# A change to a kernel

A Trainium2 kernel in raw Bass. Each change is traced through the code before it is run; then its result is given, and at the end why.

## The inputs

From the reference program:

~~~python
D_MODEL = 1024
BATCH = 1
SEQ = 1024
DEPTH = 1
DEC_BATCH = 8
DEC_SEQ = 8
PAST_LEN = 512
PAGE_SIZE = 128
DA_HEADS = 4
DA_HD = 64
DA_VD = 2 * DA_HD
DA_WIDTH = DA_HEADS * DA_VD
DA_QK = DA_HEADS * 2 * DA_HD
RW_HEADS = 8
RW_HD = 64
RW_WIDTH = RW_HEADS * RW_HD
RW_W_RANK = 64
RW_A_RANK = 64
RW_G_RANK = 128
RW_PROJ = 3 * RW_WIDTH + RW_W_RANK + RW_A_RANK + RW_G_RANK
RW_GN_EPS = 64e-5
MIX_WIDTH = DA_WIDTH + RW_WIDTH
IN_PROJ = 2 * DA_QK + DA_WIDTH + RW_PROJ
PEER_HEADS = 8
PEER_NKEYS = 128
PEER_EXPERTS = PEER_NKEYS * PEER_NKEYS
PEER_KD = 128
PEER_TOPK = 16
PEER_CHUNK = 128
ROPE_THETA = 10000.0
Q_BLOCK = 128
NORM_EPS = 1e-6
NEG_INF = -1e30
kernel_name = 'hybrid_diffattn_rwkv7_peer_step'
~~~

The reference program's inputs, by name, type and shape:

~~~text
x_prompt: float32 [1, 1024, 1024]
x_sample: float32 [8, 8, 1024]
cache_k: float32 [1, 40, 128, 4, 128]
cache_v: float32 [1, 40, 128, 4, 128]
state_wkv: float32 [1, 8, 8, 64, 64]
state_shift: float32 [1, 8, 1792]
page_table: int32 [8, 4]
attn_norm: float32 [1, 1024]
w_in: float32 [1, 1024, 3328]
w_out: float32 [1, 1024, 1024]
da_lambda_q1: float32 [1, 64]
da_lambda_k1: float32 [1, 64]
da_lambda_q2: float32 [1, 64]
da_lambda_k2: float32 [1, 64]
da_subln: float32 [1, 128]
rw_mu: float32 [1, 1792]
rw_w0: float32 [1, 512]
rw_w_up: float32 [1, 64, 512]
rw_a0: float32 [1, 512]
rw_a_up: float32 [1, 64, 512]
rw_g_up: float32 [1, 128, 512]
rw_k_k: float32 [1, 512]
rw_k_a: float32 [1, 512]
rw_r_k: float32 [1, 8, 64]
rw_ln_w: float32 [1, 512]
rw_ln_b: float32 [1, 512]
ffn_norm: float32 [1, 1024]
peer_wq: float32 [1, 1024, 2048]
peer_sub_keys: float32 [1, 8, 2, 128, 128]
peer_u: float32 [1, 16384, 1024]
peer_v: float32 [1, 16384, 1024]
final_norm: float32 [1024]
~~~

## The kernel

This version passes the check below. Parts that the changes do not touch are left out, as marked.

~~~python
from contextlib import ExitStack
import numpy as np
import concourse.bass as bass
from concourse import mybir
F32 = mybir.dt.float32
U32 = mybir.dt.uint32
I32 = mybir.dt.int32
ALU = mybir.AluOpType
ACT = mybir.ActivationFunctionType
AX_X = mybir.AxisListType.X
P = 128
D = 1024
KD = D // P
SEQ = 1024
PT = SEQ // P
NT = PT + 1
# ... lines 17 to 22 left out
H = 4
HD = 64
VD = 128
QK = H * 2 * HD
RH = 8
# ... lines 28 to 30 left out
IN = 2 * QK + H * VD + RP
# ... lines 32 to 36 left out
PH = 8
NK = 128
# ... lines 39 to 41 left out
    def __init__(self, eng, sem, start=0, carrier=None, first=0):
        self.eng, self.sem, self.n, self.carrier = eng, sem, start + first, carrier
# ... lines 44 to 49 left out
class Mem:
    def __init__(self, nc, ctx, tag):
        self.nc, self.ctx, self.tag, self.sems = nc, ctx, tag, []
    def sb(self, name, shape, dt=F32):
        return self.ctx.enter_context(self.nc.sbuf_tensor(f"{self.tag}_{name}", shape, dt))
    def ps(self, name, shape, dt=F32):
        return self.ctx.enter_context(self.nc.psum_tensor(f"{self.tag}_{name}", shape, dt))
    def sem(self, name, from_zero=False):
        sem = self.nc.alloc_semaphore(f"{self.tag}_{name}")
        if not from_zero:
            self.sems.append(sem)
        return sem
    def prime(self):
        engines = (self.nc.sync, self.nc.gpsimd, self.nc.tensor, self.nc.scalar, self.nc.vector)
        for n, s in enumerate(self.sems):
            engines[n % 5].sem_inc(s, ONE)
        self.nc.all_engine_barrier()
# ... lines 67 to 78 left out
LAST = NT - 1
NBUF = 8
NZ = 4
QW = 2 * NK
# ... lines 83 to 87 left out
LEVELS = 6
SLEVELS = 3
KEYS = PAST + ST
IG = 512
NG = (IN + IG - 1) // IG
NQ, NV = 2 * QK // IG, (2 * QK + H * VD) // IG
CW = 2 * QW
NC = PH * QW // CW
MOST = 4
NU = NG * NT
PASSES = ((0,), (1, 2, 3, 4), (5, 6, 7, 8))
UNITS = tuple((t, n) for tiles in PASSES for n in range(NG) for t in tiles)
def turns_after(g):
    t, n = UNITS[g]
    if g < NG - 1:
        return [(g // 2 + 1, g % 2)]
# ... lines 104 to 134 stand in the diff
        return arg[1] - arg[0]
    if stage == "at":
# ... lines 137 to 145 stand in the diff
    spent, at = [0.0] * len(streams), [0] * len(streams)
    order = []
# ... lines 148 to 154 left out
    for t, items in enumerate(DURING):
        costs = costs_of(items)
# ... lines 157 to 167 left out
    return P if t < LAST else SROWS
# ... lines 169 to 175 stand in the diff
    LO_TANH, LO_READY, KK_SQUARED, LO_COPIED, KK_ROOT, G_COPIED, ZA_TANH, LW_READY, E_READY = range(1, 1 + NA)
# ... lines 177 to 183 left out
    def run(slot, stage):
# ... lines 185 to 195 left out
        for n in range(TOTAL):
# ... lines 197 to 200 left out
            if t < LAST:
                for _ in range(plan[n]):
                    next(front)
                for _ in range(topk_pulls(t, k)):
                    next(choice)
        if next(front, "end") != "end":
# ... lines 207 to 213 stand in the diff
        return UNITS.index((t, NG - 1))
    def rotated_of(units):
        return sum(1 for _, n in UNITS[:units] if n < NQ)
    def copied_of(units):
        return sum(1 for _, n in UNITS[:units] if n >= NQ)
    def cols_of(n):
        return min(IG, IN - n * IG)
    hn_rows = nc.dram_tensor("scratch_hn_rows", (ROWS, D), F32, kind="Internal").ap()
# ... lines 222 to 227 stand in the diff
        st = m.sb("st", [P, 24])
# ... lines 229 to 241 left out
        scores = m.sb("scores", [P, PH, QW])
# ... lines 243 to 284 left out
        hst = m.sb("hst", [P, 4, H])
# ... lines 286 to 299 stand in the diff
        y = m.sb("y", [P, 4, QUART])
        mix = m.sb("mix", [P, D])
        with ExitStack() as early:
# ... lines 303 to 308 stand in the diff
            sstate = e.sb("sstate", [P, NPAIR, SB, RD])
# ... lines 310 to 317 left out
        with ExitStack() as early:
# ... lines 319 to 321 left out
                p = Mem(nc, inner, "tm").sb("p", [P, RP])
# ... lines 323 to 327 left out
            with ExitStack() as inner:
                i_ = Mem(nc, inner, "tm")
                X = i_.sb("X", [P, RH, CH])
                R_ = i_.sb("R", [P, W])
                SA = i_.sb("SA", [P, W])
# ... lines 333 to 340 left out
            qT = e.sb("qT", [P, H, P])
# ... lines 342 to 364 left out
        with ExitStack() as early:
            e = Mem(nc, early, "op")
            op_mT = e.sb("mT", [P, KD, P])
# ... lines 368 to 378 stand in the diff
            g = e.sb("g", [P, W])
# ... lines 380 to 405 left out
        with ExitStack() as early:
            e = Mem(nc, early, "at")
            sprob = e.sb("sprob", [P, KEYS])
# ... lines 409 to 418 stand in the diff
        psO = m.ps("psO", [P, 4, QUART])
        psH = m.ps("psH", [P, 512])
        psW = m.ps("psW", [P, 512])
        B = m.ps("B", [P, 4, 512])
        def sems(tag, names):
            return {n: m.sem(f"{tag}_{n}") for n in names.split()}
# ... lines 425 to 434 left out
        ip = sems("ip", "summed squared scaled turned xT done rotated copied split mu_in shift_in shifted shift_stored zero_in")
        ip_rope_in = [m.sem(f"ip_rope_in{i}") for i in range(MOST)]
# ... lines 437 to 442 stand in the diff
        at = sems("at", """k_in q_in v_in lam_dots lam_exp turned copied scored
            max_ready exp_done A_ready A_turned AT_ready pv_done o_copied o_squared o_sums o_root o_ready
            page_in pidx_ready sconst_in kp_turned kp_copied ATs_done ATs_copied pickw_ready oT_copied""")
        kp_in = [m.sem(f"at_kp_in{i}") for i in range(2)]
        vp_in = [m.sem(f"at_vp_in{i}") for i in range(2)]
# ... lines 448 to 456 stand in the diff
            return [ap[bass.ds(t * P, 32 * n), x * QUART:(x + 1) * QUART].rearrange("(g r) c -> r g c", r=32)
# ... lines 458 to 463 left out
        def _(sp):
            def project_stored(units):
# ... lines 466 to 474 stand in the diff
            def load_rope(t):
                sp.dma_start(ip_rope[:, t % MOST], T["rope"][rows(t), :, :]).then_inc(ip_rope_in[t % MOST], 16)
            def store_unit(g):
# ... lines 478 to 486 left out
                sp.dma_start(T["v_all"][rows(t), :] if n < NV else T["p_all"][rows(t), at_],
                             ip_o[:, g % 2, 0, 0:cn]).then_inc(ip_stored[g % 2], 16)
                if n >= NV:
                    sp.wait_ge(ip["split"], split_of(g + 1))
# ... lines 491 to 496 stand in the diff
# ... lines 497 to 504 left out
                    if 1 <= i <= len(IP):
                        kind, g, q_ = IP[i - 1]
# ... lines 507 to 512 stand in the diff
                            store_unit(g)
# ... lines 514 to 519 stand in the diff
                            if g + 2 < MOST:
                                load_rope(g + 2)
                    if i == IP_FIRST + 2:
                        sp.wait_ge(at["lam_dots"], 1)
                        sp.wait_ge(ip["shift_stored"], 16)
# ... lines 525 to 530 stand in the diff
                if t < LAST:
                    sp.dma_start(p[:], kept_rows[rows(t), :]).then_inc(s["p_in"], 16)
                    sp.dma_start(ps[:], moved_rows[t * P:t * P + P, :]).then_inc(s["p_in"], 16)
                else:
                    sp.dma_start(p[0:R], kept_rows[SEQ:SEQ + R, :]).then_inc(s["p_in"], 16)
                    for b in range(SB):
                        sp.dma_start(ps[b * ST + 1:(b + 1) * ST, :],
                                     moved_rows[1 + SEQ + b * ST:SEQ + (b + 1) * ST, :]).then_inc(s["p_in"], 16)
                    sp.dma_start(ps[0:R:ST, :], moved_shift).then_inc(s["p_in"], 16)
                    for dst, n in ((sstate, "state"), (seq_of, "seq_of"), (seq_row, "seq_row"), (cum, "cum_s"), (tot, "tot_s"),
# ... lines 541 to 555 stand in the diff
# ... lines 556 to 573 left out
            def attend_sample():
# ... lines 575 to 590 left out
                for k in range(5):
# ... lines 592 to 603 stand in the diff
                        if t == LAST:
                            load_w_out(0)
# ... lines 606 to 636 stand in the diff
            def load_hn(t):
                R = rows_of(t)
                sp.wait_ge(op["hn_stored"], 16 * (t + 1))
                if t:
                    sp.wait_ge(f["hnR_done"], 2 * NJ * t)
                sp.dma_start(hn[0:R, :], hn_rows[rows(t, R), :]).then_inc(f["hn_in"], 16)
# ... lines 643 to 657 left out
            def slot(n):
# ... lines 659 to 665 stand in the diff
# ... lines 666 to 677 left out
        def _(pool):
# ... lines 679 to 685 left out
            def constants():
# ... lines 687 to 693 left out
# ... lines 694 to 699 stand in the diff
# ... lines 700 to 707 left out
            def project(part):
                for i in range(*part):
                    if i == 0:
                        pool.wait_ge(set_up, 7)
# ... lines 712 to 718 stand in the diff
# ... lines 719 to 764 left out
        def _(pe):
            pe.wait_ge(first_in, 16 * FIRST_IN)
            def project(part):
                for i in range(*part):
# ... lines 769 to 776 left out
                    if kind == "unit":
                        t, n = UNITS[g]
# ... lines 779 to 795 stand in the diff
# ... lines 796 to 803 left out
            def mix_in_time(t):
                if t == 0:
                    pe.wait_ge(tm_const_in, 16 * TM_CONSTS_IN)
                for t in (t,):
# ... lines 808 to 814 stand in the diff
                                last = nc.tensor.transpose(B[:, 0, n * P:n * P + R], lo[0:R, n * P:(n + 1) * P], ident[0:R, 0:R])
# ... lines 816 to 860 left out
                        if 27 <= k < 47 and lv < NL:
# ... lines 862 to 865 left out
                            if (k - 27) % 4 == 2:
                                pe.wait_ge(s["x_copied"], (LEVELS - 1) * t + lv)
                                for h in range(RH):
                                    for cc in range(G):
# ... lines 870 to 873 left out
# ... lines 874 to 905 stand in the diff
                                    nc.tensor.matmul(B[cp, 1, hc], AK[cp, h, 1, :], v_of(h), start=bool(smp and h % 2),
# ... lines 907 to 913 stand in the diff
# ... lines 914 to 1045 left out
            def project_out(t):
                R = rows_of(t)
                for k in range(OP_STEPS):
# ... lines 1049 to 1055 left out
                    if 6 <= k < 14:
# ... lines 1057 to 1065 stand in the diff
                    if k == 17:
                        pe.wait_ge(op["hn_ready"], t + 1)
                        for n in range(KD):
                            last = nc.tensor.transpose(B[:, n // 4, n % 4 * P:n % 4 * P + R], op_hn[0:R, n * P:(n + 1) * P],
# ... lines 1070 to 1098 stand in the diff
                    if k == TOPK_STEPS - 3:
# ... lines 1100 to 1155 left out
        def _(act):
            act.wait_ge(set_up, 7)
            def project(part):
                for i in range(*part):
                    kind, g, q_ = IP[i - 1] if 1 <= i <= len(IP) else ("end", 0, 0)
                    if kind == "turn" and q_ == 1:
# ... lines 1162 to 1165 left out
                        nc.scalar.activation(ip_r[:, 1, g:g + 1], ip_r[:, 0, g:g + 1], ACT.Sqrt, bias=eps[:, 0:1],
                                             scale=1.0 / D).then_inc(ip["squared"], 1)
                    if kind == "unit" and q_ == 1 and UNITS[g][1] >= NQ:
                        t, n = UNITS[g]
# ... lines 1170 to 1187 stand in the diff
                            nc.scalar.activation(lo[0:R, 64:128], ps[0:R, 3 * W + 64:3 * W + 128], ACT.Copy)
# ... lines 1189 to 1220 left out
                        if k in (20, 21):
                            for n in ((0, 1) if k == 20 else (2, 3)):
                                dst = (qrT, bkT)[n // 2][:, n % 2, :, 0:R]
                                act.wait_ge(s["turned"], 4 * t + n + 1)
                                nc.scalar.activation(dst, B[:, (n + 1) % 4, :].rearrange("p (n t) -> p n t", n=NPAIR)[:, :, 0:R],
                                                     ACT.Copy).then_inc(s["copied"], 1)
                        lv = (k - 27) // 4 + 1
                        if 27 <= k < 47 and lv < NL and (k - 27) % 4 == 1:
# ... lines 1229 to 1235 stand in the diff
                            if kc == 1:
                                act.wait_ge(s["r_done"], u + 1)
# ... lines 1238 to 1316 left out
            def project_out(t):
                R = rows_of(t)
                for k in range(OP_STEPS):
# ... lines 1320 to 1332 left out
                    if k == 18:
                        for half in range(2):
                            act.wait_ge(op["hn_turned"], 2 * t + half + 1)
# ... lines 1336 to 1354 stand in the diff
                for k in range(TOPK_STEPS):
# ... lines 1356 to 1416 left out
        def _(dve):
# ... lines 1418 to 1441 left out
            def scale_rope(t):
# ... lines 1443 to 1446 left out
                nc.vector.tensor_scalar(rope, rope, ip_r[:, 2, t:t + 1], None, ALU.mult).then_inc(ip["scaled"], 1)
# ... lines 1448 to 1454 stand in the diff
                dve.wait_ge(ip["scaled"], UNITS[g][0] + 1)
# ... lines 1456 to 1473 left out
            def project(part):
                for i in range(*part):
                    if 1 <= i <= len(IP):
# ... lines 1477 to 1479 left out
                        if kind == "unit" and q_ == 1 and UNITS[g][1] < NQ:
# ... lines 1481 to 1486 stand in the diff
                            scale_rope(g)
                    if i == IP_FIRST:
                        dve.wait_ge(ip["shift_in"], 16)
                        dve.wait_ge(ip["mu_in"], 16)
# ... lines 1491 to 1496 stand in the diff
                return ap.unsqueeze(2).broadcast_to([R, RH, RD])
            def mix_in_time(t):
                if t == 0:
                    dve.wait_ge(tm_const_in, 16 * TM_CONSTS_IN)
                for t in (t,):
# ... lines 1502 to 1506 left out
                    def level_mask(n):
# ... lines 1508 to 1514 stand in the diff
# ... lines 1515 to 1583 left out
                                nc.vector.tensor_tensor(tt, tt, B[0:R, 0:2, 256:512], ALU.subtract).then_inc(s["t_ready"], 1)
# ... lines 1585 to 1675 left out
            def attend(t):
# ... lines 1677 to 1679 left out
                for t in (t,):
                    n = (t + 1) * P
# ... lines 1682 to 1687 stand in the diff
# ... lines 1688 to 1948 left out
    at = np.arange(P)
# ... lines 1950 to 1982 left out
    for stage in (in_projection, attention, time_mixing, out_projection, peer):
# ... lines 1984 to 1993 left out
    T, arrays = {}, {}
    for name, v in a.items():
        arrays[f"in_{name}"] = v
        T[name] = nc.dram_tensor(f"in_{name}", v.shape, mybir.dt.from_np(v.dtype), kind="ExternalInput").ap()
    for name, shape in OUTS.items():
        T[name] = nc.dram_tensor(f"out_{name}", shape, F32, kind="ExternalOutput").ap()
    for name, shape in SCRATCH.items():
        T[name] = nc.dram_tensor(f"scratch_{name}", shape, F32, kind="Internal").ap()
# ... lines 2002 to 2004 left out
    end = SEQ + SROWS
# ... lines 2006 to 2012 left out
~~~

## The check

Each version is built for the chip and then run in the instruction-level simulator with its race detector on. The run must end, and the outputs must be finite and agree with the reference within bounds. A version can fail by a data race, a semaphore race, a deadlock, NaN or inf, wrong values, a read of memory that it has not written, or a refusal by the build. The simulator fills memory that was never written with NaN and refuses most reads of bytes that still belong to an earlier tile.

## Change 1, to the kernel above

~~~diff
--- before.py
+++ after.py
@@ -104,31 +104,45 @@
     early = {(1, 0): [(4, 0)], (2, 0): [(4, 1)], (1, NG - 1): [(5, 0)], (2, NG - 1): [(5, 1), (6, 0)],
              (3, NG - 1): [(6, 1)], (5, 0): [(7, 0), (7, 1)], (6, 0): [(8, 0), (8, 1)]}
     return early.get((t, n), [])
+def fold_order():
+    order = [("T", 0, 0), ("T", 0, 1)]
+    for c in range(1, 2 * PH):
+        order += [("T", c, 0), ("T", c, 1), ("R", c - 1, 0), ("R", c - 1, 1)]
+    return tuple(order + [("R", 2 * PH - 1, 0), ("R", 2 * PH - 1, 1)])
+FOLD = fold_order()
 def projection_steps():
     steps = [("turn", 0, 0), ("turn", 0, 1)]
     for g in range(NU):
         steps += [("unit", g, 0), ("unit", g, 1)] + [("turn", t, half) for t, half in turns_after(g)]
+        if g == NG - 1:
+            steps += [("fold", u, 0) for u in range(len(FOLD))]
     return tuple(steps)
 IP = projection_steps()
 IP_STEPS = len(IP) + 3
-IP_FIRST = IP.index(("unit", NG, 0))
-IP_HALF = (IP_FIRST + IP_STEPS) // 2 - 6
+IP_FIRST = IP.index(("fold", 0, 0))
+IP_COST = {"unit": 3.4, "turn": 1.0, "fold": 1.0, "end": 0.5}
+def ip_cost(i):
+    return IP_COST[IP[i][0] if i < len(IP) else "end"]
+IP_HALF = IP.index(("unit", 5 * NG + 2, 0))
 FILL = (((("ip", (0, IP_FIRST)),),),
         ((("ip", (IP_FIRST, IP_HALF)),), (("gap", 4), ("tm", 0), ("at", 0), ("op", 0))),
         ((("ip", (IP_HALF, IP_STEPS)),), (("tm", 1), ("at", 1), ("op", 1)), (("topk", 0),)))
 DURING = tuple((("tm", t + 2), ("at", t + 2), ("op", t + 2)) for t in range(LAST - 1))
-COST = {"gap": 3.0, "ip": 3.3, "tm": 1.9, "at": 1.3, "op": 2.0, "topk": 1.8}
+COST = {"gap": 3.0, "tm": 1.9, "at": 1.3, "op": 2.2, "topk": 1.8}
 COST_LAST_AT = 3.3
 LAST_OP_BY = 64
 TM_LABELS = tuple(k for k in range(66) if k not in (1, 4, 5, 13))
+TM_LABELS_LAST = tuple(sorted(TM_LABELS + (48.25, 48.5, 48.75, 52.25, 52.5, 52.75)))
 AT_STEPS = 45
 SB_STEPS = 6
 SB_LEAD = 10
 SB_LONG = 12
-OP_STEPS = 40
+OP_STEPS = 32
 TOPK_STEPS = 8 * PH // 2 + 6
 TOPK_FROM, TOPK_FROM_LAST, TOPK_TO = 2, 66, 120
 ACT_LAG, SUM_LAG = 2, 3
+def tm_labels(t):
+    return TM_LABELS if t < LAST else TM_LABELS_LAST
 def steps_of(item):
     stage, arg = item
     if stage == "ip":
@@ -137,9 +151,15 @@
         return AT_STEPS if arg < LAST else SB_LEAD + 5 + SB_STEPS * (SB - 1) + SB_LONG
     if stage == "gap":
         return arg
-    return {"tm": len(TM_LABELS), "op": OP_STEPS, "topk": TOPK_STEPS}[stage]
+    return {"tm": len(tm_labels(arg)) if stage == "tm" else 0, "op": OP_STEPS, "topk": TOPK_STEPS}[stage]
 def costs_of(items):
-    return [COST_LAST_AT if item == ("at", LAST) else COST[item[0]] for item in items for _ in range(steps_of(item))]
+    costs = []
+    for item in items:
+        if item[0] == "ip":
+            costs += [ip_cost(i) for i in range(*item[1])]
+        else:
+            costs += [COST_LAST_AT if item == ("at", LAST) else COST[item[0]]] * steps_of(item)
+    return costs
 def merged(streams):
     costs = [costs_of(items) for items in streams]
     left = [sum(c) for c in costs]
@@ -169,7 +189,8 @@
 def peer(nc, T):
     slots = [(t, j, h) for t in range(NT) for j in range(NJ if t < LAST else NJ // 2) for h in range(PH)]
     TOTAL = len(slots)
-    loads = [n for _ in PASSES for n in range(NG)]
+    loads = [("w_in", n) for n in range(NG)] + [("peer_wq", n) for n in range(NC)]
+    loads += [("w_in", n) for _ in PASSES[1:] for n in range(NG)]
     plan = pulls()
     FIRST_IN, CONSTS_IN, TM_CONSTS_IN = 2, 7, 15
     NA, ND = 9, 4
@@ -207,7 +228,17 @@
             raise ValueError("steps are left over")
     def load_of(g):
         t, n = UNITS[g]
-        return NG * next(i for i, tiles in enumerate(PASSES) if t in tiles) + n
+        i = next(i for i, tiles in enumerate(PASSES) if t in tiles)
+        return NG * i + n + (NC if i else 0)
+    def bank_of(g):
+        return (g if g < NG else g + len(FOLD)) % 3
+    def fold_load(c_):
+        return NG + c_ // 4
+    def fold_bank(u):
+        return (NG + u) % 3
+    def fold_evicted(u):
+        half = FOLD[u][2]
+        return half, sum(1 for v_ in FOLD[:u + 1] if v_[2] == half)
     def last_of(load):
         return max(g for g in range(NU) if load_of(g) == load)
     def last_unit(t):
@@ -222,6 +253,7 @@
     kept_rows = nc.dram_tensor("scratch_kept_rows", (ROWS, RP), F32, kind="Internal").ap()
     moved_rows = nc.dram_tensor("scratch_moved_rows", (1 + ROWS, RP), F32, kind="Internal").ap()
     moved_shift = nc.dram_tensor("scratch_moved_shift", (SB, RP), F32, kind="Internal").ap()
+    wk_rows = nc.dram_tensor("scratch_wk_rows", (NC, P, 4, KD * NK), F32, kind="Internal").ap()
     with ExitStack() as ctx:
         m = Mem(nc, ctx, "pe")
         ident = m.sb("ident", [P, P])
@@ -286,14 +318,15 @@
         with ExitStack() as early:
             e = Mem(nc, early, "ip")
             ip_w = e.sb("w", [P, 2, KD, IG])
-            ip_x = e.sb("x", [P, D])
-            ip_g = e.sb("g", [P, KD])
-            ip_rope = e.sb("rope", [P, MOST, 4, 32])
-            ip_r = e.sb("r", [P, 3, NT])
+            ip_xT = e.sb("xT", [P, MOST, KD, P])
+            ip_o = e.sb("o", [P, 2, 3, IG])
             ip_turn = e.sb("turn", [P, 2, 512])
             mu = e.sb("mu", [P, RP])
-            ip_xT = e.sb("xT", [P, MOST, KD, P])
-            ip_o = e.sb("o", [P, 2, 3, IG])
+            e.sb("hold_hnR", [P, 2 * P])
+            ip_x = e.sb("x", [P, D])
+            ip_rope = e.sb("rope", [P, MOST, 4, 32])
+            ip_g = e.sb("g", [P, KD])
+            ip_r = e.sb("r", [P, 3, NT])
         buf = [m.sb(f"buf{b}", [P, 2 * D]) for b in range(NBUF)]
         hnR = m.sb("hnR", [P, 2, D])
         hn = m.sb("hn", [P, D])
@@ -303,6 +336,12 @@
             e = Mem(nc, early, "at")
             kT = e.sb("kT", [P, H, SEQ])
             vs = e.sb("v", [P, PT, H * VD])
+        with ExitStack() as early:
+            e = Mem(nc, early, "wk")
+            keys = e.sb("keys", [P, PH, 2, NK])
+            wqT = e.sb("wqT", [P, 2, D])
+            e.sb("hold_v", [P, H * VD])
+            wkc = e.sb("wkc", [P, 2, KD, NK])
         with ExitStack() as early:
             e = Mem(nc, early, "tm")
             big = e.sb("big", [P, NPAIR, SB, CH])
@@ -368,11 +407,6 @@
             op_h = e.sb("h", [P, D])
             op_gf = e.sb("gf", [P, D])
             op_hn = e.sb("hn", [P, D])
-        with ExitStack() as early:
-            e = Mem(nc, early, "op")
-            op_qT = e.sb("qT", [P, 2, 4, P])
-            e.sb("hold_h", [P, D])
-            op_keys = e.sb("keys", [P, 2, 4, NK])
         m.sb("small_part", [P, 4 * D])
         with ExitStack() as early:
             e = Mem(nc, early, "tm")
@@ -409,10 +443,10 @@
             vnew = e.sb("vnew", [ST, 2, H * VD])
             at_sq.append(e.sb("sq_s", [P, H * VD]))
         with ExitStack() as early:
-            w_out = Mem(nc, early, "op").sb("w", [P, 2, KD, 512])
+            w_out = Mem(nc, early, "op").sb("w", [P, KD, D])
         with ExitStack() as early:
             e = Mem(nc, early, "op")
-            wqr = e.sb("wq", [P, 2, KD, CW])
+            wkr = e.sb("wkr", [P, 2, 4, KD, NK])
         m.sb("large_part", [P, 8 * D])
         with ExitStack() as early:
             ipB = Mem(nc, early, "ip").ps("B", [P, 3, 512])
@@ -437,6 +471,9 @@
         ip_w_in = [m.sem(f"ip_w_in{i}") for i in range(2)]
         ip_x_in = [m.sem(f"ip_x_in{i}") for i in range(2)]
         ip_stored = [m.sem(f"ip_stored{i}") for i in range(2)]
+        wk = sems("wk", "keys_in done")
+        wk_stored = [m.sem(f"wk_stored{i}") for i in range(2)]
+        wk_out = [m.sem(f"wk_out{i}") for i in range(2)]
         s = sems("tm", """act_part dve_part p_in sstate_in lo_turned lora_done cum_done turned copied
             paired masked ml_ready x_done x_copied y_done t_ready sp_ready r_done r_copied sa_done sa_copied yy_done
             st_done state_ready big_ready y_centered y_squared y_sum y_root out_ready state_stored""")
@@ -448,9 +485,8 @@
         vnew_in = [m.sem(f"at_vnew_in{i}") for i in range(2)]
         w_out_in = [m.sem(f"op_w_out_in{i}") for i in range(2)]
         op = sems("op", """h_in gf_in turned copied summed added h_stored squared root hn_ready
-            hn_stored hn_turned hnT q_done q_copied scores_done sc_copied""")
-        wq_in = [m.sem(f"op_wq_in{i}") for i in range(2)]
-        keys_in = [m.sem(f"op_keys_in{i}") for i in range(2)]
+            hn_stored hn_turned hnT scores_done sc_copied""")
+        wk_in = [m.sem(f"op_wk_in{i}") for i in range(2)]
         block = ctx.enter_context(nc.Block())
         def quarters(ap, t):
             n = 4 if t < LAST else 2
@@ -466,9 +502,10 @@
                 for i in range(2):
                     sp.wait_ge(ip_stored[i], stored_of(units, i))
             def load_w(i):
-                cn = cols_of(loads[i])
-                at_ = loads[i] * IG
-                sp.dma_start(ip_w[:, i % 2, :, 0:cn], T["w_in"].rearrange("(k p) n -> p k n", p=P)[:, :, at_:at_ + cn]
+                name, n = loads[i]
+                cn = cols_of(n) if name == "w_in" else IG
+                at_ = n * IG
+                sp.dma_start(ip_w[:, i % 2, :, 0:cn], T[name].rearrange("(k p) n -> p k n", p=P)[:, :, at_:at_ + cn]
                              ).then_inc(ip_w_in[i % 2], 16)
             def load_x(t):
                 sp.dma_start(ip_xs[t % 2], T["x"][rows(t), :]).then_inc(ip_x_in[t % 2], 16)
@@ -491,6 +528,13 @@
                     sp.dma_start(moved_rows[1 + t * P:1 + (t + 1) * P, at_], ip_o[:, g % 2, 1, 0:cn]
                                  ).then_inc(ip_stored[g % 2], 16)
                     sp.dma_start(kept_rows[rows(t), at_], ip_o[:, g % 2, 2, 0:cn]).then_inc(ip_stored[g % 2], 16)
+            def store_fold(u):
+                c_ = FOLD[u][1]
+                for v_ in (u - 1, u):
+                    i, n = fold_evicted(v_)
+                    sp.wait_ge(wk_out[i], n)
+                sp.dma_start(wk_rows[c_ // 4, :, c_ % 4, :],
+                             wkc[:, c_ % 2].rearrange("p k n -> p (k n)")).then_inc(wk_stored[c_ % 2], 16)
             def project(part):
                 for i in range(*part):
                     if i == 0:
@@ -507,6 +551,9 @@
                         if kind == "unit" and q_ == 1 and last_of(load_of(g)) == g and load_of(g) + 2 < len(loads):
                             sp.wait_ge(ip["done"], g + 1)
                             load_w(load_of(g) + 2)
+                        if kind == "fold" and FOLD[g][0] == "T" and FOLD[g][1] % 4 == 3 and FOLD[g][2] == 1:
+                            sp.wait_ge(wk["done"], g + 1)
+                            load_w(fold_load(FOLD[g][1]) + 2)
                     if 2 <= i < len(IP) + 2:
                         kind, g, q_ = IP[i - 2]
                         if kind == "unit" and q_ == 1:
@@ -514,6 +561,8 @@
                             t, n = UNITS[g]
                             if n == 1 and t + MOST < NT:
                                 load_rope(t + MOST)
+                        if kind == "fold" and FOLD[g][0] == "R" and FOLD[g][2] == 1:
+                            store_fold(g)
                         if kind == "turn" and q_ == 1 and g + 2 < NT:
                             sp.wait_ge(ip["summed"], g + 1)
                             load_x(g + 2)
@@ -525,6 +574,9 @@
                         sp.wait_ge(ip["zero_in"], 16)
                         load_p(0)
                     yield
+            def fold_stored():
+                for i in range(2):
+                    sp.wait_ge(wk_stored[i], 16 * PH)
             def load_p(t):
                 project_stored(last_unit(t) + 1)
                 R = rows_of(t)
@@ -541,15 +593,17 @@
                                    (tri, "tri_s")):
                         sp.dma_start(dst[:], T[n]).then_inc(s["sstate_in"], 16)
             def load_w_out(half):
-                sp.dma_start(w_out[:, half], T["w_out"].rearrange("(k p) n -> p k n", p=P)[
-                    :, :, half * 512:(half + 1) * 512]).then_inc(w_out_in[half], 16)
+                sp.dma_start(w_out[:, 4 * half:4 * half + 4], T["w_out"].rearrange("(k p) n -> p k n", p=P)[
+                    :, 4 * half:4 * half + 4]).then_inc(w_out_in[half], 16)
             def mix_in_time(t):
-                for k in TM_LABELS:
+                for k in tm_labels(t):
                     if k == 2:
                         if t:
                             sp.wait_ge(op["scores_done"], NC * t)
                         sp.dma_start(at_k[:], T["k_all"][rows(t), :]).then_inc(at["k_in"], 16)
                         sp.dma_start(mix[:, 0:QK], T["q"][rows(t), :]).then_inc(at["q_in"], 16)
+                        if t == 1:
+                            fold_stored()
                         if t < LAST:
                             sp.dma_start(vs[:, t, :], T["v_all"][rows(t), :]).then_inc(at["v_in"], 16)
                     if k == 64 and t == LAST:
@@ -592,12 +646,11 @@
                     yield
             def project_out(t):
                 R = rows_of(t)
-                def load_wq(c_):
-                    sp.dma_start(wqr[:, c_ % 2], T["peer_wq"].rearrange("(k p) n -> p k n", p=P)[:, :, c_ * CW:(c_ + 1) * CW]
-                                 ).then_inc(wq_in[c_ % 2], 16)
-                def load_keys(c_):
-                    sp.dma_start(op_keys[:, c_ % 2].rearrange("p (h c) n -> p h c n", h=2), T["sub_keys"][:, 2 * c_:2 * c_ + 2]
-                                 ).then_inc(keys_in[c_ % 2], 16)
+                def load_wk(c_):
+                    if t == 0 and c_ == 0:
+                        fold_stored()
+                    sp.dma_start(wkr[:, c_ % 2].rearrange("p c k n -> p c (k n)"), wk_rows[c_]
+                                 ).then_inc(wk_in[c_ % 2], 16)
                 for k in range(OP_STEPS):
                     if k == 0:
                         sp.wait_ge(at["o_ready"], t + 1)
@@ -606,31 +659,28 @@
                             load_w_out(1)
                         sp.dma_start(op_h[0:R], T["x"][rows(t, R), :]).then_inc(op["h_in"], 16)
                         sp.dma_start(op_gf[:], T["ffn_norm"].partition_broadcast(P)).then_inc(op["gf_in"], 16)
-                    if k in (10, 14):
-                        sp.wait_ge(op["summed"], 2 * t + (k - 6) // 4)
-                        load_wq((k - 10) // 4)
+                    if k == 14:
+                        sp.wait_ge(op["summed"], 2 * t + 2)
+                        load_wk(0)
+                        load_wk(1)
                     if k == 15:
                         sp.wait_ge(op["added"], t + 1)
                         sp.dma_start(T["h"][rows(t, R), :], op_h[0:R]).then_inc(op["h_stored"], 16)
                     if k == 17:
                         sp.wait_ge(op["hn_ready"], t + 1)
                         sp.dma_start(hn_rows[rows(t, R), :], op_hn[0:R]).then_inc(op["hn_stored"], 16)
-                        load_keys(0)
-                        load_keys(1)
-                    if k in (23, 27):
-                        sp.wait_ge(op["q_done"], NC * t + (k - 19) // 4)
-                        load_wq((k - 23) // 4 + 2)
-                    if k in (26, 30):
-                        sp.wait_ge(op["scores_done"], NC * t + (k - 22) // 4)
-                        load_keys((k - 26) // 4 + 2)
-                    if k == OP_STEPS - 1 and t < LAST:
-                        load_after(t)
-                    yield
-            def load_after(t):
-                sp.wait_ge(op["scores_done"], NC * (t + 1))
-                sp.wait_ge(op["h_stored"], 16 * (t + 1))
-                sp.wait_ge(op["hn_stored"], 16 * (t + 1))
-                load_p(t + 1)
+                    if k in (21, 24):
+                        sp.wait_ge(op["scores_done"], NC * t + (k - 18) // 3)
+                        load_wk((k - 21) // 3 + 2)
+                    if k == 25 and t == 1:
+                        sp.wait_ge(ip["summed"], NT)
+                        load_hn(0)
+                    if k == 25 and t < LAST:
+                        sp.wait_ge(op["hn_turned"], 2 * t + 2)
+                        sp.wait_ge(op["h_stored"], 16 * (t + 1))
+                        sp.wait_ge(op["hn_stored"], 16 * (t + 1))
+                        load_p(t + 1)
+                    yield
             def topk(t):
                 for _ in range(TOPK_STEPS):
                     yield
@@ -659,7 +709,6 @@
                 t, k = n // PER, n % PER
                 if n == 0:
                     project_stored(NU)
-                    load_hn(0)
                     load_y(0)
                 if t and k == 4:
                     load_gy(t)
@@ -694,6 +743,7 @@
                 pool.dma_start(p[0:SB, :], T["shift"]).then_inc(ip["shift_in"], 16)
                 none = T["x"][ROWS - 2:ROWS, :].rearrange("a b -> (a b)").unsqueeze(0)
                 pool.dma_start(moved_rows[0:1, :], none[:, 0:RP]).then_inc(ip["zero_in"], 16)
+                pool.dma_start(keys[:], T["sub_keys"]).then_inc(wk["keys_in"], 16)
                 pool.dma_start(wa_0[0:1, :], T["rw_w0"].unsqueeze(0)).then_inc(tm_const_in, 16)
                 pool.dma_start(wa_0[64:65, :], T["rw_a0"].unsqueeze(0)).then_inc(tm_const_in, 16)
                 for n in vec:
@@ -712,7 +762,7 @@
                         constants()
                     yield
             def mix_in_time(t):
-                for _ in TM_LABELS:
+                for _ in tm_labels(t):
                     yield
             def project_out(t):
                 for _ in range(OP_STEPS):
@@ -779,17 +829,45 @@
                         load = load_of(g)
                         if q_ == 0:
                             pe.wait_ge(ip["xT"], 2 * t + 2)
-                            if g >= 3 and UNITS[g - 3][1] < NQ:
+                            if NG <= g < NG + 3:
+                                half, n_ = fold_evicted(len(FOLD) + g - NG - 3)
+                                pe.wait_ge(wk_out[half], n_)
+                            elif g >= 3 and UNITS[g - 3][1] < NQ:
                                 pe.wait_ge(ip["rotated"], rotated_of(g - 2))
                             elif g >= 3:
                                 pe.wait_ge(ip["copied"], copied_of(g - 2))
                             pe.wait_ge(ip_w_in[load % 2], 16 * (load // 2 + 1))
                         for k in range(4 * q_, 4 * q_ + 4):
-                            last = nc.tensor.matmul(ipB[:, g % 3, 0:cols_of(n)], ip_xT[:, t % MOST, k, :],
+                            last = nc.tensor.matmul(ipB[:, bank_of(g), 0:cols_of(n)], ip_xT[:, t % MOST, k, :],
                                                     ip_w[:, load % 2, k, 0:cols_of(n)], start=(k == 0), stop=(k == KD - 1))
                         if q_ == 1:
                             last.then_inc(ip["done"], 1)
-                    yield
+                    if kind == "fold":
+                        fold_keys(g)
+                    yield
+            def fold_keys(u):
+                what, c_, half = FOLD[u]
+                h, cc, load = c_ // 2, c_ % 2, fold_load(c_)
+                if u < 3:
+                    pe.wait_ge(ip["copied"], copied_of(NG + u - 2))
+                else:
+                    i, n = fold_evicted(u - 3)
+                    pe.wait_ge(wk_out[i], n)
+                if what == "T":
+                    pe.wait_ge(ip_w_in[load % 2], 16 * (load // 2 + 1))
+                    for k in range(4):
+                        last = nc.tensor.transpose(ipB[:, fold_bank(u), k * P:(k + 1) * P],
+                                                   ip_w[:, load % 2, 4 * half + k, c_ % 4 * NK:(c_ % 4 + 1) * NK], ident[:])
+                else:
+                    pe.wait_ge(wk["keys_in"], 16)
+                    for v_ in (FOLD.index(("T", c_, 0)), FOLD.index(("T", c_, 1))):
+                        i, n = fold_evicted(v_)
+                        pe.wait_ge(wk_out[i], n)
+                    for k in range(4):
+                        d = 4 * half + k
+                        last = nc.tensor.matmul(ipB[:, fold_bank(u), k * NK:(k + 1) * NK], wqT[:, c_ % 2, d * P:(d + 1) * P],
+                                                keys[:, h, cc, :], start=True, stop=True)
+                last.then_inc(wk["done"], 1)
             def from_state(n, pr, cp, bank, smp):
                 if not smp:
                     nc.tensor.matmul(B[cp, bank, pr * P:(pr + 1) * P], qrT[:, n, pr, cp],
@@ -808,7 +886,7 @@
                     R, smp = rows_of(t), int(t == LAST)
                     G = 1 if smp else 2
                     NL = SLEVELS if smp else LEVELS
-                    for k in TM_LABELS:
+                    for k in tm_labels(t):
                         if k == 8:
                             pe.wait_ge(s["act_part"], NA * t + LO_READY)
                             for n in range(2):
@@ -874,32 +952,35 @@
                                         last = nc.tensor.matmul(B[cp, bank, 256 + col:256 + col + CH], X[cp, h, :], Tt[cp, h, :],
                                                                 start=True, stop=True)
                                 last.then_inc(s["y_done"], 1)
-                        cc, kc = (k - 48) // 6, (k - 48) % 6
+                        cc, kc = int(k - 48) // 6, (k - 48) % 6
                         if 48 <= k < 48 + 6 * G:
                             u = 2 * t + cc
                             cp = slice(cc * CH, (cc + 1) * CH)
                             def v_of(h):
                                 return ps[cp, 2 * W + h * RD:2 * W + (h + 1) * RD]
-                            if kc == 0:
-                                pe.wait_ge(s["t_ready"], LEVELS * t + NL)
-                                pe.wait_ge(s["sp_ready"], u + 1)
-                                for h in range(RH):
+                            if kc == 0 or smp and kc < 1:
+                                if kc == 0:
+                                    pe.wait_ge(s["t_ready"], LEVELS * t + NL)
+                                    pe.wait_ge(s["sp_ready"], u + 1)
+                                for h in (range(int(8 * kc), int(8 * kc) + 2) if smp else range(RH)):
                                     if h % 2 == 0:
                                         from_state(0, h // 2, cp, 2, smp)
                                     last = nc.tensor.matmul(B[cp, 2, h * CH:(h + 1) * CH], AK[cp, h, 0, :], v_of(h),
                                                             start=bool(smp and h % 2), stop=True, skip_group_check=True)
-                                last.then_inc(s["r_done"], 1)
+                                if h == RH - 1:
+                                    last.then_inc(s["r_done"], 1)
                             if kc == 2:
                                 pe.wait_ge(s["r_copied"], u + 1 + smp)
                                 for h in range(RH):
                                     last = nc.tensor.matmul(B[cp, 3, h * CH:(h + 1) * CH], Tt[cp, h, :],
                                                             R_[cp, h * CH:(h + 1) * CH], start=True, stop=True)
                                 last.then_inc(s["sa_done"], 1)
-                            if kc == 4:
-                                pe.wait_ge(s["sa_copied"], u + 1)
-                                if smp:
-                                    pe.wait_ge(s["sp_ready"], u + 2)
-                                for h in range(RH):
+                            if kc == 4 or smp and 4 < kc < 5:
+                                if kc == 4:
+                                    pe.wait_ge(s["sa_copied"], u + 1)
+                                    if smp:
+                                        pe.wait_ge(s["sp_ready"], u + 2)
+                                for h in (range(int(8 * (kc - 4)), int(8 * (kc - 4)) + 2) if smp else range(RH)):
                                     if h % 2 == 0:
                                         from_state(1, h // 2, cp, 1, smp)
                                     hc = slice(h * CH, (h + 1) * CH)
@@ -907,7 +988,8 @@
                                                      stop=False, skip_group_check=True)
                                     last = nc.tensor.matmul(B[cp, 1, hc], AB[cp, h, 1, :], SA[cp, hc], start=False, stop=True,
                                                             skip_group_check=True)
-                                last.then_inc(s["yy_done"], 1)
+                                if h == RH - 1:
+                                    last.then_inc(s["yy_done"], 1)
                                 if not smp:
                                     for h in range(RH):
                                         hp = slice(64 * (h % 2), 64 * (h % 2) + 64)
@@ -1057,9 +1139,10 @@
                         half, n0 = (k - 6) // 4, (k - 6) % 4 * 2
                         if n0 == 0:
                             pe.wait_ge(op["copied"], 2 * t + 2)
-                            pe.wait_ge(w_out_in[half], 16 * (t + 1))
+                        if half == 0 and n0 in (0, 4):
+                            pe.wait_ge(w_out_in[n0 // 4], 16 * (t + 1))
                         for n in (n0, n0 + 1):
-                            last = nc.tensor.matmul(B[0:R, 2 + half, :], op_mT[:, n, 0:R], w_out[:, half, n, :], start=(n == 0),
+                            last = nc.tensor.matmul(B[0:R, 2 + half, :], op_mT[:, n, 0:R], w_out[:, n, half * 512:(half + 1) * 512], start=(n == 0),
                                                     stop=(n == KD - 1))
                         if n0 == 6:
                             last.then_inc(op["summed"], 1)
@@ -1070,29 +1153,16 @@
                                                        ident[0:R, 0:R])
                             if n % 4 == 3:
                                 last.then_inc(op["hn_turned"], 1)
-                    if 19 <= k < 19 + 4 * NC:
-                        n_, j = (k - 19) // 4, (k - 19) % 4
-                        if j == 0:
+                    if 19 <= k < 19 + 3 * NC and (k - 19) % 3 < 2:
+                        n_, q_ = (k - 19) // 3, (k - 19) % 3
+                        if q_ == 0:
                             pe.wait_ge(op["hnT"], 2 * t + 2)
-                            pe.wait_ge(wq_in[n_ % 2], 16 * (2 * t + n_ // 2 + 1))
-                            if n_ >= 2:
-                                pe.wait_ge(op["q_copied"], NC * t + n_ - 1)
-                        for n in range(KD):
-                            last = nc.tensor.matmul(B[:, n_ % 2, j * P:j * P + R], wqr[:, n_ % 2, n, j * P:(j + 1) * P],
-                                                    mix[:].rearrange("p (k t) -> p k t", k=KD)[:, n, 0:R],
-                                                    start=(n == 0), stop=(n == KD - 1))
-                        if j == 3:
-                            last.then_inc(op["q_done"], 1)
-                    if k in (24, 28, 32, 36):
-                        n_ = (k - 24) // 4
-                        pe.wait_ge(op["q_copied"], NC * t + n_ + 1)
-                        pe.wait_ge(keys_in[n_ % 2], 16 * (2 * t + n_ // 2 + 1))
-                        if n_ >= 2:
-                            pe.wait_ge(op["sc_copied"], NC * t + n_ - 1)
-                        for j in range(4):
-                            last = nc.tensor.matmul(B[0:R, 2 + n_ % 2, j * NK:(j + 1) * NK], op_qT[:, n_ % 2, j, 0:R],
-                                                    op_keys[:, n_ % 2, j, :], start=True, stop=True)
-                        last.then_inc(op["scores_done"], 1)
+                            pe.wait_ge(wk_in[n_ % 2], 16 * (2 * t + n_ // 2 + 1))
+                        for n in range(4 * q_, 4 * q_ + 4):
+                            last = nc.tensor.matmul(B[0:R, n_, :], mix[:].rearrange("p (k t) -> p k t", k=KD)[:, n, 0:R],
+                                                    wkr[:, n_ % 2, :, n, :], start=(n == 0), stop=(n == KD - 1))
+                        if q_ == 1:
+                            last.then_inc(op["scores_done"], 1)
                     yield
             def topk(t):
                 for k in range(TOPK_STEPS):
@@ -1170,18 +1240,29 @@
                         act.wait_ge(ip["done"], g + 1)
                         act.wait_ge(ip_stored[g % 2], stored_of(g, g % 2))
                         act.wait_ge(ip["scaled"], t + 1)
-                        nc.scalar.activation(ip_o[:, g % 2, 0, 0:cols_of(n)], ipB[:, g % 3, 0:cols_of(n)], ACT.Copy,
+                        nc.scalar.activation(ip_o[:, g % 2, 0, 0:cols_of(n)], ipB[:, bank_of(g), 0:cols_of(n)], ACT.Copy,
                                              scale=ip_r[:, 2, t:t + 1]).then_inc(ip["copied"], 1)
+                    if kind == "fold" and FOLD[g][2] == 0:
+                        fold_keys(g)
                     if i == IP_FIRST:
                         act.wait_ge(at["lam_dots"], 1)
                         nc.scalar.activation(lam[:, 0:2], lam[:, 2:4], ACT.Exp).then_inc(at["lam_exp"], 1)
                     yield
+            def fold_keys(u):
+                what, c_, _ = FOLD[u]
+                act.wait_ge(wk["done"], u + 1)
+                if what == "T":
+                    nc.scalar.activation(wqT[:, c_ % 2, 0:512], ipB[:, fold_bank(u), :], ACT.Copy).then_inc(wk_out[0], 1)
+                else:
+                    act.wait_ge(wk_stored[c_ % 2], 16 * (c_ // 2))
+                    nc.scalar.activation(wkc[:, c_ % 2, 0:4, :], ipB[:, fold_bank(u), :].rearrange("p (k n) -> p k n", k=4),
+                                         ACT.Copy).then_inc(wk_out[0], 1)
             def mix_in_time(t):
                 for t in (t,):
                     R, smp = rows_of(t), int(t == LAST)
                     G = 1 if smp else 2
                     NL = SLEVELS if smp else LEVELS
-                    for k in TM_LABELS:
+                    for k in tm_labels(t):
                         if k == 6:
                             act.wait_ge(s["dve_part"], ND * t + MIXED)
                             nc.scalar.activation(lo[0:R, 0:64], ps[0:R, 3 * W:3 * W + 64], ACT.Tanh)
@@ -1229,7 +1310,7 @@
                             act.wait_ge(s["x_done"], LEVELS * t + lv + 1)
                             nc.scalar.activation(X[0:R].rearrange("p (f h) k -> p f (h k)", f=2), B[0:R, 0:2, 0:256],
                                                  ACT.Copy).then_inc(s["x_copied"], 1)
-                        cc, kc = (k - 48) // 6, (k - 48) % 6
+                        cc, kc = int(k - 48) // 6, (k - 48) % 6
                         if 48 <= k < 48 + 6 * G:
                             u = 2 * t + cc
                             cp = slice(cc * CH, (cc + 1) * CH)
@@ -1336,19 +1417,12 @@
                             nc.scalar.activation(mix[:].rearrange("p (k t) -> p k t", k=KD)[:, 4 * half:4 * half + 4, 0:R],
                                                  B[:, half, :].rearrange("p (k t) -> p k t", k=4)[:, :, 0:R],
                                                  ACT.Copy).then_inc(op["hnT"], 1)
-                    if k in (23, 27, 31, 35):
-                        n_ = (k - 23) // 4
-                        act.wait_ge(op["q_done"], NC * t + n_ + 1)
-                        if n_ >= 2:
-                            act.wait_ge(op["scores_done"], NC * t + n_ - 1)
-                        nc.scalar.activation(op_qT[:, n_ % 2, :, 0:R], B[:, n_ % 2, :].rearrange("p (j t) -> p j t", j=4)[:, :, 0:R],
-                                             ACT.Copy).then_inc(op["q_copied"], 1)
-                    if k in (25, 29, 33, 37):
-                        n_ = (k - 25) // 4
+                    if k >= 21 and k % 3 == 0 and (k - 21) // 3 < NC:
+                        n_ = (k - 21) // 3
                         act.wait_ge(op["scores_done"], NC * t + n_ + 1)
                         if t:
                             act.wait_ge(c["sc_read"], PH * (t - 1) + 2 * n_ + 2)
-                        nc.scalar.activation(scores[0:R, 2 * n_:2 * n_ + 2, :].rearrange("p h n -> p (h n)"), B[0:R, 2 + n_ % 2, :],
+                        nc.scalar.activation(scores[0:R, 2 * n_:2 * n_ + 2, :].rearrange("p h n -> p (h n)"), B[0:R, n_, :],
                                              ACT.Copy).then_inc(op["sc_copied"], 1)
                     yield
             def topk(t):
@@ -1448,7 +1522,7 @@
             def rotate(g):
                 rope = ip_rope[:, UNITS[g][0] % MOST]
                 cos = rope[:, 0:2, :].unsqueeze(1).broadcast_to([P, 2 * H, 2, 32])
-                src = ipB[:, g % 3, :].rearrange("p (h s d) -> p h s d", h=2 * H, s=2)
+                src = ipB[:, bank_of(g), :].rearrange("p (h s d) -> p h s d", h=2 * H, s=2)
                 pr = ip_turn[:, 0, :].rearrange("p (h s d) -> p h s d", h=2 * H, s=2)
                 sw = ip_turn[:, 1, :].rearrange("p (h s d) -> p h s d", h=2 * H, s=2)
                 dve.wait_ge(ip["done"], g + 1)
@@ -1481,6 +1555,8 @@
                             rotate(g)
                         if kind == "unit" and q_ == 1 and UNITS[g][1] >= NV:
                             split(g)
+                        if kind == "fold" and FOLD[g][2] == 1:
+                            fold_keys(g)
                     if 2 <= i < len(IP) + 2:
                         kind, g, q_ = IP[i - 2]
                         if kind == "turn" and q_ == 1:
@@ -1491,6 +1567,15 @@
                         nc.vector.tensor_tensor(p[0:SB, :], p[0:SB, :], mu[0:SB, :], ALU.mult).then_inc(ip["shifted"], 1)
                         constants()
                     yield
+            def fold_keys(u):
+                what, c_, _ = FOLD[u]
+                dve.wait_ge(wk["done"], u + 1)
+                if what == "T":
+                    nc.vector.tensor_copy(wqT[:, c_ % 2, 512:1024], ipB[:, fold_bank(u), :]).then_inc(wk_out[1], 1)
+                else:
+                    dve.wait_ge(wk_stored[c_ % 2], 16 * (c_ // 2))
+                    nc.vector.tensor_copy(wkc[:, c_ % 2, 4:8, :], ipB[:, fold_bank(u), :].rearrange("p (k n) -> p k n", k=4)
+                                          ).then_inc(wk_out[1], 1)
             def heads(ap, n=RH):
                 return ap.rearrange("p (h d) -> p h d", h=n)
             def over(ap, R):
@@ -1508,7 +1593,7 @@
                         nc.vector.tensor_tensor(ML[0:R, n % 2], AB[0:R, :, 0, :],
                                                 lev[0:R, n, :].unsqueeze(1).broadcast_to([R, RH, CH]),
                                                 ALU.mult).then_inc(s["ml_ready"], 1)
-                    for k in TM_LABELS:
+                    for k in tm_labels(t):
                         if k == 3:
                             if t in (0, LAST):
                                 if smp:
@@ -1682,6 +1767,8 @@
                     for k in range(AT_STEPS):
                         if k == 5:
                             dve.wait_ge(at["turned"], 2 * t + 1)
+                            if t == 0:
+                                dve.wait_ge(wk["done"], len(FOLD))
                             nc.vector.tensor_copy(kT[:, :, t * P:(t + 1) * P], B[:, 0, :].rearrange("p (h t) -> p h t", h=H)
                                                   ).then_inc(at["copied"], 1)
                         if k == 6:
~~~

### Trace

1. The diff, in order.
 - Scheduling: `FOLD`, "fold" steps after unit NG-1, `IP_FIRST`, `IP_HALF`, costs, `OP_STEPS` 40 to 32, six fractional labels for the last tile.
 - `loads` gains four `peer_wq` blocks; `load_of`, `bank_of`, `fold_bank`, `fold_evicted` are new or changed.
 - DRAM `wk_rows` is new. The ip arena is reordered.
 - A "wk" overlay (`keys`, `wqT`, `wkc`) is laid on `kT`/`vs`. `op_qT`, `op_keys` and `wqr` go, `wkr` comes, and `w_out` is reshaped.
 - Semaphores `wk`, `wk_stored`, `wk_out` and `wk_in` are added; `q_done`, `q_copied`, `wq_in` and `keys_in` are removed.
 - SP: `store_fold`, `fold_stored`, `load_wk`; `load_hn(0)` and `load_p(t+1)` move to op step 25.
 - PE, ACT and DVE: fold work, scores straight from `wkr`, the last tile's matmuls split over labels.

2. Sizes. RP=1792, so IN=3328, NG=7, NQ=2, NV=3, NC=4, NU=63. `FOLD` has 64 entries: T0,0 T0,1 T1,0 T1,1 R0,0 R0,1 T2,0 ... R15,1. There are 7+4+14=25 loads.

3. Does the weight double buffer keep its count? Units 5 and 6 trigger loads 7 and 8. The folds of chunks 3, 7, 11 and 15 trigger 9, 10, 11 and 12. Pass 1 has `load_of` = 7+n+4, so 11 comes first and its end loads 13. Load 11 waits 16*6 in slot 1, after loads 1, 3, 5, 7, 9 and 11. The counts agree.

4. PSUM banks. Fold u uses (7+u)%3. For u=0 the previous user is unit 4, covered by `copied_of(5)`; for u=2 it is unit 6, covered by `copied_of(7)`. From u=3, `fold_evicted(u-3)` names the engine and count. Unit 7 has bank 71%3=2, as has fold 61, and it waits on `fold_evicted(61)`. Unit 10 again looks at unit 7. Every reuse has its wait.

5. Can T2 overwrite `wqT` slot 0 while R0 reads it? T2,0 is u=6, and its evictor waits `wk["done"]` at 7. R0 is u=4,5, and the Trainium skill's TensorE page says matmuls complete in program order. `wkc` slot reuse at c=2 waits `wk_stored[0]` at 16, so each store has landed before the next on that semaphore. R waits both T evictions and `keys_in`. Closed.

6. Arithmetic. T gives `wqT`[kd, d]; R gives [d, key]. `wk_rows[c_//4, :, c_%4]` returns as `wkr[:, n_%2, c, k, n]`, and the score matmul sums the eight k with hnT: (hn·Wq)·K regrouped. The output has 512 columns, and rhs `[P,4,NK]` also 512, one bank. `keys` has the layout the removed `sub_keys[:, 2*c_:2*c_+2]` load implied. `w_out` splits by k: n0=0 waits load 0, n0=4 load 1.

7. Overlay in bytes: `kT` 0-16384, `vs` 16384-32768. `keys` 0-8192, `wqT` to 16384, `hold_v` to 18432, `wkc` to 26624. `vs[:,0]` falls entirely under `hold_v`, so its early load is harmless. `vs[:,1]` follows `fold_stored()`. The first `kT` write waits `wk["done"]` at 64. Could that block DVE before its own evictions? Folds cost 64 of about 278 in the ip stream, while attend(0) step 5 lies about halfway through its stream of about 259; the merger, as far as printed, balances the two, so evictions are issued first.

8. The ip arena: w 0-32768, xT to 49152, o to 61440, turn to 65536, mu to 72704, hold to 73728, x to 77824, rope to 79872, then g and r. Afterwards the bufs take 0-65536, `hnR` 65536-73728, `hn` 73728-77824, then `y`. So `hn` is exactly `ip_x`, and its early load waits `ip["summed"]` at 9. `load_x` already reuses x on that semaphore alone. Can SP block there? Turn (8,1) is the last step before `IP_HALF`, and `load_x(8)` is issued earlier still; it cannot.

9. Side effects of that order: `ip_o` now lies in buf6 and buf7, and `mu` under `hnR`. The buf gather waits and the `hnR` writer's waits are left out. `load_y(0)` still follows `project_stored(NU)`. The buf arena already held w, xT and turn, so some wait for the projection's end must stand there, but whether it includes the stores is not printed.

10. `load_p(t+1)` loses its `scores_done` wait. `op_qT` and `op_keys` left the small arena, which then holds mT, h, gf and hn; `hn_turned`, `h_stored` and `hn_stored` cover the last uses of h and hn, and PE is past mT by then. Is a later writer of the large arena still ordered after the `wkr` reads? ACT waits all four `scores_done` in its copies and PE is in order. SP waits `scores_done` again at tm step 2 before `at_k`, and loads `w_out` later. DVE's first tm writes after `p_in` have no printed wait on the scores; their buffers are left out. This stays a risk, not a finding.

11. Does `load_p(1)` at op(0) step 25 block SP? It needs unit 31 stored. After that store is issued about 38 of 278 remains in ip; at step 25 about 15 of 259 remains in the other stream. The store comes first, with moderate margin.

12. Scores banks: n_=0,1 hold hn transposes, covered by `hnT`; banks 2,3 hold the output projection, consumed before `hn_ready`, which PE awaited at 17. `wkr` loads 0 and 1 follow `summed` 2t+2; loads 2 and 3 follow `scores_done` 1 and 2.

13. Fractional labels: 48, 48.25, 48.5 and 48.75 take heads 0-1, 2-3, 4-5 and 6-7; 52.25 gives kc 4.25 and start head 2. `int(k - 48) // 6` is 0. The increments fire once, at h=7. All printed engines use `tm_labels(t)`.

14. Weighing: banks, weight slots, fold chain, overlay and arithmetic close. The riskiest new access is `load_p(t+1)` and what follows it, closed for the printed parts by `sp.wait_ge(op["hn_turned"], 2 * t + 2)` and the two store waits. Should the forecast be wrong, a data race in step 9 or 10 is the likeliest form. The version is expected to pass.

Verdict before the run: it passes the check (chance of passing: 64 in 100).

### Result

The version passed the check. It also gave the right result on a Trainium2 chip.

## Why change 1 passed

A near version deadlocked:

~~~text
DeadlockException: Deadlock detected!
simulate(): machine quiescent with 40 timeline(s) still parked — deadlock:
  Core 0: SP waits for an instruction of its own.
  Core 0: SP is stuck at I-330 (EventSemaphore, just before kernel.py:585): pe_ip_st
~~~

From that version to this one:

~~~diff
--- before.py
+++ after.py
@@ -124,6 +124,5 @@
 def ip_cost(i):
     return IP_COST[IP[i][0] if i < len(IP) else "end"]
-IP_HALF = next(i for i in range(IP_FIRST, IP_STEPS)
-               if sum(ip_cost(j) for j in range(IP_FIRST, i)) >= 0.5 * sum(ip_cost(j) for j in range(IP_FIRST, IP_STEPS)))
+IP_HALF = IP.index(("unit", 5 * NG + 2, 0))
 FILL = (((("ip", (0, IP_FIRST)),),),
         ((("ip", (IP_FIRST, IP_HALF)),), (("gap", 4), ("tm", 0), ("at", 0), ("op", 0))),
~~~

The tightest place is `load_p(1)`, moved to step 25 of `op(0)`. Its `project_stored(last_unit(t) + 1)` makes SP wait for the stores through unit 31, and SP issues those stores itself in its `project` steps. They must therefore come earlier in SP's own order. That is a rule of the code, and the message repeats it: "SP waits for an instruction of its own".

`IP_HALF = IP.index(("unit", 5 * NG + 2, 0))` keeps this. It ends the slice beside `op(0)` just before unit 37. Stores trail by two steps, and two turns follow unit 36, so the slice stores through unit 36.

The near version cut at half the cost. From `IP_FIRST` the costs are 64 for folds, 56 units at 6.8, 10 turns and 1.5 for ends, 456.3 in all, with half at 228.15. The sum passes that after the second half of unit 30 (229.2), so the cut was at unit 31. With the two-step lag that slice stores only through unit 29, and the stores of units 30 and 31 come after `op(0)`. The stuck name `pe_ip_st` is cut short; it is likely one of `ip_stored`, awaited in `load_p(1)`.

The trace in hindsight. Step 11 decided it: it asked whether SP blocks on the store of unit 31 and found that store issued first. Its numbers recount: 37.6 of 278 left, against 15.4 of 258.7 at step 25. It did not name `IP_HALF` as the line that makes this so, and step 14 credits `hn_turned` and the store waits, which guard the buffers and not this self-wait. 

Steps 7 and 11 lean on the left-out merger. Steps 9 and 10 left open the waits on the buf arena and DVE's first writes after `p_in`; the passing simulator run found no race there, and the right result on the chip agrees without proving them ordered.

To carry over. When a load that waits on stores issued by the same queue is moved earlier, or the cut between interleaved step streams moves, find the last store it needs, add the issue lag, and check that it falls before the wait in that queue's program order.
